# A change to a kernel

A Trainium2 kernel in raw Bass. Each change is traced through the code before it is run; then its result is given, and at the end why.

## The inputs

From the reference program:

~~~python
D_MODEL = 2048
BATCH = 1
SEQ = 256
DEPTH = 1
ATT_HEADS = 16
ATT_KV_HEADS = 2
HEAD_DIM = 64
ATT_WIDTH = ATT_HEADS * HEAD_DIM
KV_WIDTH = ATT_KV_HEADS * HEAD_DIM
GROUP = ATT_HEADS // ATT_KV_HEADS
WINDOW = 128
BLOCK = 128
ROT_DIM = HEAD_DIM // 4
ROPE_THETA = 500000.0
HG_HEADS = 8
HG_EXPAND = 128
HG_HEAD_V = 128
HG_F_WIDTH = HG_HEADS * HG_EXPAND
HG_V_WIDTH = HG_HEADS * HG_HEAD_V
CHUNK = 64
N_LB = DEPTH + 1
FFN_HIDDEN = ((8 * D_MODEL // 3 + 255) // 256) * 256
N_MOD = 6
IN_COLS = ATT_WIDTH + 2 * KV_WIDTH + 2 * HG_F_WIDTH + 2 * HG_V_WIDTH + 2 * D_MODEL
EPS = 1e-6
PLE_DIM = 256
ATT_HEAD_DIM = 64
ATT_WIDTH_2 = D_MODEL // 2
ATT_HEADS_2 = ATT_WIDTH_2 // ATT_HEAD_DIM
BAND_CHUNKS = 9
MAX_REL_DIST = 256
GLA_HEADS = 4
GLA_WIDTH = D_MODEL // 2
GLA_DV = GLA_WIDTH // GLA_HEADS
GLA_KEY_WIDTH = GLA_WIDTH // 2
GLA_DK = GLA_KEY_WIDTH // GLA_HEADS
GLA_GATE_RANK = 16
GLA_GATE_TAU = 16.0
MIX_WIDTH = ATT_WIDTH_2 + GLA_WIDTH
D_FF = 5632
CONV_WIDTH = 3
def setup_inputs(seed=0):
    out = dict(first_inputs(seed))
    for name, value in second_inputs(seed + 1).items():
        if name != "x":
            out[name + "_2"] = value
    return out
def setup_inputs(seed=0):
    import zlib
    import numpy as np
    out = dict(_drawn_inputs(seed))
    spreads = {}
    factors = {'attn_sinks': 2.68,
     'hg_lower_bounds': 3.502,
     'gla_norm_w_2': 3.563,
     'b_ffn_conv_2': 4.668,
     'norm_ple_w_2': 27.221,
     'att_rel_bias_2': 3.854}
    for name, (base, spread) in spreads.items():
        noise = np.random.default_rng([zlib.crc32(name.encode()), seed]).standard_normal(out[name].shape)
        drawn = base * np.exp(spread * noise) if base else spread * noise
        out[name] = __import__('jax').numpy.asarray(drawn.astype(out[name].dtype))
    for name, factor in factors.items():
        out[name] = (out[name] * factor).astype(out[name].dtype)
    return out
~~~

## The kernel

This version passes the check below. Parts that the changes do not touch are left out, as marked.

~~~python
from contextlib import ExitStack, contextmanager
import numpy as np
import concourse.bass as bass
from concourse import mybir
from concourse.alu_op_type import AluOpType as ALU
ACT = mybir.ActivationFunctionType
AX_X = mybir.AxisListType.X
F32 = mybir.dt.float32
F32R = mybir.dt.float32r
I32 = mybir.dt.int32
P = 128
TOK = 256
TT = TOK // P
D = 2048
KD = D // P
COLS = 512
# ... lines 17 to 55 left out
class Phase:
    def __init__(self, plan, iters, groups, mod=None, quarters=False, pair0=0):
# ... lines 58 to 115 left out
        plan.fill = [a + iters * b for a, b in zip(plan.fill, per)]
        self.q0, self.qper = list(plan.q), [0, 0]
        self.pair, self.use = [], []
# ... lines 119 to 124 left out
        plan.q = [a + iters * b for a, b in zip(plan.q, self.qper)]
# ... lines 126 to 130 left out
        after = self.split_turn
# ... lines 132 to 158 left out
    def free(self, i, g):
        p = self.pair[g]
        return 1 + self.q0[p] + i * self.qper[p] + self.use[g]
    def freed(self, i, g):
        return self.free(i, g) + 1
# ... lines 164 to 173 left out
        self.up1, self.down1 = [], []
# ... lines 175 to 177 left out
        self.mix_in2 = Phase(self, 1, [full] * 8 + [(KD, RANK)] + [full] * 4
                             + [half] * (D // COLS))
# ... lines 180 to 298 left out
def build_program(nc, a, out):
    plan = Plan()
    bank0, bank_full0 = bank_bases(plan)
    with ExitStack() as ctx:
# ... lines 303 to 305 left out
        def sem(name):
            if name not in sems:
                sems[name] = ctx.enter_context(nc.semaphore(name))
            return sems[name]
        X0 = -(-nc.sbuf_base // 32) * 32
        x = sb("x", [P, TT, D])
        tokbuf = sb("tokbuf", [P, TT, D])
        h_both = sb("h_both", [P, 2, KD, TOK], F32R)
        h_hi, h_lo = h_both[:, 0, :, :], h_both[:, 1, :, :]
# ... lines 315 to 323 left out
        mod_cols = sb("mod_cols", [P, 5 * KD])
        a_cols = sb("a_cols", [P, 2, KD])
# ... lines 326 to 330 left out
        stats = sb("stats", [P, 8, 4])
# ... lines 332 to 349 left out
        def place(name, kb, shape, dt=F32):
            size = 4
            for n in shape[1:]:
                size *= n
            assert kb * 1024 + size <= ARENA_KB * 1024, name
            return nc.alloc_sbuf_tensor_at(name, shape, dt, offset=ARENA0 + int(kb * 1024))
# ... lines 356 to 393 left out
        junk0 = place("junk0", 58, [P, D])
        junk = place("junk", 50, [P, D])
# ... lines 396 to 423 left out
        p_lo = place("p_lo", 64, [P, PLE // P, TOK], F32R)
        junk_p = place("junk_p", 0, [P, D])
        proj = place("proj", 8, [P, 4, TT, COLS])
# ... lines 427 to 432 stand in the diff
        psum = [pairs[:, 2 * n:2 * n + 2, :] for n in range(2)]
        bank = ctx.enter_context(nc.psum_tensor("bank", [P, 4, COLS], F32))
        whole = tmp[:].rearrange("p t b c -> p t (b c)")
        conv_in = tmp[:].rearrange("p a b t -> p (a b) t")
        merged_att = [tokbuf[:, :, 0:COLS], tokbuf[:, :, COLS:2 * COLS], merged_2[:],
# ... lines 438 to 440 left out
        psum_free = [sem("psum_free0"), sem("psum_free1")]
# ... lines 442 to 462 left out
        def mod_of(ph):
            return next(x[1] for x in MODS if x[0] is ph)
        def mod_column(ph, i, n):
            return MOD_COLUMNS[mod_of(ph)][n] + i
        def mod_place(ph, n):
            return 0 if ph is plan.mix_in and n < FIRST_PLACE else 1
        def mod_buffer(ph, n):
            return n % 2 if ph.buffers == 2 else 0
        def mod_bias_uses(ph, i, n):
            first, per = [0, 0], [0, 0]
            for other, *_ in MODS:
# ... lines 474 to 476 left out
                if other is ph:
# ... lines 478 to 541 left out
        def mod_pe(pe, ph, i, g, only=None):
            for n, due in enumerate(ph.sums):
# ... lines 544 to 547 left out
                stage, k = mod_bank(ph, i, n)
                pe.wait_ge(split_lo, ph.mod_done(i, n))
                pe.wait_ge(bank_free[3], fill(stage, 3, k))
# ... lines 551 to 553 left out
                pe.wait_ge(bank_full[3], filled(stage, 3, k))
                pe.sem_inc(sem("mod_summed"), 1)
        def mod_dve(dve, ph, i, g, only=None):
            for n, due in enumerate(ph.sums):
                if (due != g) if only is None else n != only:
                    continue
                stage, k = mod_bank(ph, i, n)
                dve.wait_ge(bank_full[3], filled(stage, 3, k))
# ... lines 562 to 586 left out
        def split_w_lo(dve, ph, i, first, last):
            for idx in range(first, last):
                m, slot, _, _, rs, h, full, ncol = ph.half(i, idx)
                for kind, turn, n, number, inc in ph.vector_items(i, idx):
                    if kind == "mod":
                        add_mod(dve, ph, turn, n, number, inc)
                        continue
                    dve.wait_ge(split_hi, m + 1)
                    nc.vector.tensor_tensor(w_lo[:, slot, :, 0:ncol],
                                            raw[:, rs, 2 * h:2 * h + 2, 0:ncol],
                                            w_hi[:, slot, :, 0:ncol].bitcast(F32),
                                            ALU.subtract).then_inc(split_lo, inc)
        def span(ph, g, final=False, part=None):
# ... lines 600 to 606 left out
        def products(pe, ph, i, g, hi, lo, k_first=0, transposed=False, ready=None,
# ... lines 608 to 611 left out
            if part[0] == 0:
                pe.wait_ge(psum_free[ph.pair[g]], ph.free(i, g))
# ... lines 614 to 705 left out
        def first_h_dve(dve, chain, q):
# ... lines 707 to 729 left out
            nc.vector.tensor_tensor(h_lo[:, 4 * q:4 * q + 4, :], tmp[:].rearrange("p a b t -> p (a b) t"),
                                    h_hi[:, 4 * q:4 * q + 4, :].bitcast(F32), ALU.subtract
                                    ).then_inc(sem("first_lo"), 1)
        def first_h_act(act, q):
            act.wait_ge(sem("first_scaled"), q + 1)
            nc.scalar.activation(h_hi[:, 4 * q:4 * q + 4, :], tmp[:].rearrange("p a b t -> p (a b) t"),
# ... lines 736 to 739 left out
        def transpose_pe(pe, stage, src, tiles, r=None, first=0):
            for b in range(tiles // 2):
                transpose_pair_pe(pe, stage, src, b, r, first)
        def transpose_pair_pe(pe, stage, src, b, r=None, first=0):
            pe.wait_ge(bank_free[b % 4], fill(stage, b % 4, b // 4))
            for k in range(2):
                for t in range(TT):
                    o = bank[:, b % 4, (2 * k + t) * P:(2 * k + t + 1) * P]
                    tile = src[:, t, (first + 2 * b + k) * P:(first + 2 * b + k + 1) * P]
                    if r is None:
                        mm = pe.transpose(o, tile, ident[:])
                    else:
                        mm = pe.matmul(o, tile, diag[:, t, :], start=(k == 0 and t == 0),
                                       stop=(k == 1 and t == 1), skip_group_check=True)
            mm.then_inc(bank_full[b % 4], 1)
        def up_products(pe, ph, i, g, stage, ready=None, part=(0, 8)):
            region = pairs if g == 0 else bank
            if part[0] == 0:
                if g == 0:
                    for n in range(2):
                        pe.wait_ge(psum_free[n], ph.free(i, n))
                else:
                    for b in range(4):
                        pe.wait_ge(bank_free[b], fill(stage, b, i))
            start, stop = (ph.end[g - 1] if g else 0), ph.end[g]
            for idx in range(start + part[0], start + part[1]):
# ... lines 766 to 769 left out
                for kk in range(2):
# ... lines 771 to 773 left out
                    for f in range(4):
                        cols_ = slice(f * P, (f + 1) * P)
                        pe.matmul(region[:, f, :].rearrange("p (s t) -> p s t", s=2),
                                  w_hi[:, slot, kk, cols_], h_both[:, :, k, :], start=first, stop=False,
                                  skip_group_check=True)
# ... lines 779 to 794 stand in the diff
                    split_w_hi(act, between, 0, b - 1, b)
                if shift is not None:
                    act.wait_ge(sem(f"{stage}_scaled"), b + 1)
                    nc.scalar.activation(hi[:, 2 * b:2 * b + 2, :], tmp[:, b % 2, :, :], ACT.Copy
                                         ).then_inc(sem(f"{stage}_hi"), 1)
                    continue
                act.wait_ge(bank_full[b % 4], filled(stage, b % 4, b // 4))
                if gain is None:
                    nc.scalar.activation(hi[:, 2 * b:2 * b + 2, :],
                                         bank[:, b % 4, :].rearrange("p (k t) -> p k t", k=2),
                                         ACT.Copy).then_inc(sem(f"{stage}_hi"), 1)
                    continue
                for k in range(2):
                    f = 2 * b + k
                    nc.scalar.activation(hi[:, f, :], bank[:, b % 4, k * TOK:(k + 1) * TOK],
                                         ACT.Identity, scale=gain[:, f:f + 1]
# ... lines 811 to 817 stand in the diff
                                        hi[:, 2 * b:2 * b + 2, :].bitcast(F32), ALU.subtract
                                        ).then_inc(bank_free[b % 4], 1)
            if shift is not None:
                for b in range(tiles // 2):
                    dve.wait_ge(bank_full[b % 4], filled(stage, b % 4, b // 4))
                    if b >= 2:
                        dve.wait_ge(bank_free[(b - 2) % 4], emptied(stage, (b - 2) % 4, (b - 2) // 4))
                    for k in range(2):
                        f = 2 * b + k
                        ins = nc.vector.tensor_scalar(
                            tmp[:, b % 2, k, :], bank[:, b % 4, k * TOK:(k + 1) * TOK],
                            gain[:, f:f + 1], shift[:, f:f + 1], ALU.mult, ALU.add)
# ... lines 830 to 835 stand in the diff
                if between:
                    split_w_lo(dve, between, 0, 7, 8)
                return
            for b in range(tiles // 2):
                if between and b > 4:
                    split_w_lo(dve, between, 0, b - 1, b)
                if gain is None:
                    dve.wait_ge(sem(f"{stage}_hi"), b + 1)
                    nc.vector.tensor_tensor(lo[:, 2 * b:2 * b + 2, :],
                                            bank[:, b % 4, :].rearrange("p (k t) -> p k t", k=2),
                                            hi[:, 2 * b:2 * b + 2, :].bitcast(F32), ALU.subtract
                                            ).then_inc(bank_free[b % 4], 1)
                    continue
                dve.wait_ge(sem(f"{stage}_hi"), 2 * b + 2)
                for k in range(2):
                    f = 2 * b + k
                    ins = nc.vector.scalar_tensor_tensor(
# ... lines 853 to 858 stand in the diff
            if isinstance(stage, list):
                stage, b = stage[b]
            pe.wait_ge(bank_free[b % 4], emptied(stage, b % 4, b // 4))
        def squares_act(act, src):
            for t in range(TT):
                if t:
                    act.wait_ge(sem("squares"), t)
                nc.scalar.activation(junk0[:], src[:, t, :], ACT.Square,
                                     accum_out=stats[:, 0, t:t + 1]).then_inc(sem("squares"), 1)
        def rms_pool(pool, chain, r):
            pool.wait_ge(sem("squares"), 2 * (r + 1))
            chain(nc.gpsimd.tensor_scalar(stats[:, r, 2:4], stats[:, r, 0:2], 1.0 / D, EPS,
                                          ALU.mult, ALU.add))
            nc.gpsimd.tensor_tensor(stats[:, r, 2:4], stats[:, r, 2:4], minus_half[:, 0:2],
                                    ALU.pow).then_inc(sem("rms"), 1)
        def normed_dve(dve, r):
            dve.wait_ge(sem("rms"), r + 1)
            for t in range(TT):
                nc.vector.tensor_scalar(diag[:, t, :], ident[:], stats[:, r, 2 + t:3 + t], None,
                                        ALU.mult).then_inc(sem("normed"), 1)
        def part_squares_act(act, r, src, sums, c, second=None):
            for t in range(TT):
                if second and t:
                    act.wait_ge(second, 1)
                nc.scalar.activation(junk[:, t * COLS:(t + 1) * COLS], src(t), ACT.Square,
                                     accum_out=sums[:, t, c]).then_inc(sem(f"part_squares{r}"), 1)
                act.wait_ge(sem(f"part_squares{r}"), TT * PART[r] + t + 1)
            PART[r] += 1
        PART = [0] * 8
# ... lines 888 to 911 stand in the diff
                o = bank[:, hh, :]
                rows_ = slice(HD * (h % 2), HD * (h % 2) + HD)
                kk = k[rows_, k_tile(h), :]
# ... lines 915 to 920 left out
        def toep_back(h, n):
            row = toep[:, h, 0:n]
            return bass.AP(tensor=row.tensor, offset=row.offset + n - 1, ap=[row.ap[0], [-1, n]])
        def softmax_dve(dve, chain, r, b, s, mask):
            if r == 1:
                dve.wait_ge(sem("toep_masked"), 1)
            for hh in range(4):
# ... lines 928 to 930 left out
                for t, part in ((0, slice(0, P)), (1, slice(P, 3 * P))):
# ... lines 932 to 943 left out
        def softmax_act(act, r, b, s):
            act.wait_ge(sem(f"attn{r}_max"), b + 1)
            for hh in range(4):
                for t, part in ((0, slice(0, P)), (1, slice(P, 3 * P))):
                    nc.scalar.activation(s[:, hh, part], s[:, hh, part], ACT.Exp,
                                         bias=nmx[:, r, b, t, hh:hh + 1],
                                         accum_out=rsum[:, r, b, t, hh:hh + 1]
# ... lines 951 to 1088 left out
        def recurrence_outputs_dve(dve, r):
# ... lines 1090 to 1101 left out
            nc.vector.tensor_tensor(tokbuf[:, :, D // 2:], junk[:].rearrange("p (t c) -> p t c", t=TT),
                                    tokbuf[:, :, D // 2:], ALU.mult).then_inc(sem(f"heads{r}_ready"), 1)
# ... lines 1104 to 1138 left out
        def gain_of(name):
            return cols[:, ROW[name]:ROW[name] + KD]
# ... lines 1141 to 1156 left out
        def _(sp):
# ... lines 1158 to 1192 left out
            for part, (g0, n) in enumerate(FFN_PARTS):
                load_phase(sp, plan.up1[part], lambda i, g, k0, nk, ncol: cut(
                    W_fi, k0, nk, (i + g0) * COLS + g * FFN, ncol))
                if part == 0:
                    sp.wait_ge(sem("x_ready"), 8)
# ... lines 1198 to 1222 left out
            for t in range(TT):
                for n in range(2):
                    sp.wait_ge(sem(("result0", "result1", "result2")[t + t * n]), 1 if t else n + 1)
                    half = slice(n * D // 2, (n + 1) * D // 2)
                    sp.dma_start(o[:, t, half], tokbuf[:, t, half]).then_inc(sem("stored"), 16)
            sp.wait_ge(sem("stored"), 16 * 2 * TT)
        @block.scalar
        def _(act):
# ... lines 1231 to 1276 left out
            for g in range(4, len(ph.groups)):
                for s, part in enumerate(parts(ph, g)):
# ... lines 1279 to 1295 left out
                    if part[1] == ph.end[g] - (ph.end[g - 1] if g else 0):
                        act.wait_ge(w_used, ph.done(0, g))
                        ps, free = psum[ph.pair[g]], psum_free[ph.pair[g]]
                        if g < 5:
                            nc.scalar.activation(qs[:, 4 * (g - 3):4 * (g - 2), :].rearrange("p h t -> p (h t)"),
                                                 ps[:].rearrange("p b c -> p (b c)"), ACT.Silu
                                                 ).then_inc(free, 1)
                        elif g < 7:
                            nc.scalar.activation(logf[:, 4 * (g - 5):4 * (g - 4), :].rearrange("p h t -> p (h t)"),
                                                 ps[:].rearrange("p b c -> p (b c)"), ACT.Sigmoid
                                                 ).then_inc(free, 1)
                        elif g < 9:
                            nc.scalar.activation(vh[:, :, (g - 7) * COLS:(g - 6) * COLS], ps[:], ACT.Copy
                                                 ).then_inc(free, 1)
                        elif g < 11:
                            nc.scalar.activation(
                                tokbuf[:, :, D // 2 + (g - 9) * COLS:D // 2 + (g - 8) * COLS],
                                ps[:], ACT.Sigmoid).then_inc(free, 1)
                        elif g < 19 and g % 2:
                            if g > 11:
                                act.wait_ge(psum_free[ph.pair[g - 1]], ph.freed(0, g - 1))
                            nc.scalar.activation(sig_a[:], ps[:], ACT.Sigmoid).then_inc(free, 1)
                        elif g < 27 and g % 2:
                            if g > 19:
                                act.wait_ge(psum_free[ph.pair[g - 1]], ph.freed(0, g - 1))
                            nc.scalar.activation(sig_b[:], ps[:], ACT.Sigmoid).then_inc(free, 1)
                        elif g > 26:
# ... lines 1323 to 1328 stand in the diff
                            nc.scalar.activation(q_t[:, 2 * b:2 * b + 2, :],
                                                 bank[:, b, :].rearrange("p (k t) -> p k t", k=2),
                                                 ACT.Copy).then_inc(bank_free[b], 1)
# ... lines 1332 to 1347 left out
                    if at == (19, 0):
                        act.wait_ge(w_used, ph.done(0, 18))
                        act.dma_start(x[:, :, :], a["x"].rearrange("b (t p) d -> p (b t) d", p=P)
                                      ).then_inc(sem("x_again"), 16)
# ... lines 1352 to 1355 left out
                    if at == (26, 0):
                        split_act(act, "merged_a", h_hi, 8)
                    if at == (26, 1):
                        split_act(act, "merged_b", h_hi[:, 8:, :], 4)
# ... lines 1360 to 1366 stand in the diff
                def up1_act(i, begun=0):
                    split_w_hi(act, ph, i, *span(ph, 0, part=(begun, 8)))
                    act.wait_ge(w_used, ph.done(i, 0))
# ... lines 1370 to 1381 left out
                with turns(act, ph.iters) as i:
                    for g in range(2):
                        split_w_hi(act, ph, i, *span(ph, g))
                        if part == 0:
                            act.wait_ge(w_used, ph.done(i, g))
                            nc.scalar.activation(tokbuf[:, :, bass.ds(i * 2 * COLS + g * COLS, COLS)],
                                                 psum[g][:], ACT.Copy).then_inc(psum_free[g], 1)
                        else:
                            act.wait_ge(psum_free[g], ph.freed(i, g))
                            for t in range(TT):
# ... lines 1392 to 1398 stand in the diff
            split_act(act, "norm2", h_hi, KD, gain_of("norm_mix_w_2"), between=plan.mix_in2)
            act.wait_ge(sem("rms"), 5)
            act.dma_start(w_up_g[:], a["w_gla_gate_up_2"][0]).then_inc(sem("w_up_g_full"), 16)
            ph = plan.mix_in2
            for g in range(len(ph.groups)):
                for s, part in enumerate(parts(ph, g)):
# ... lines 1405 to 1420 left out
                    if g <= 12 and s == 2:
                        act.wait_ge(w_used, ph.done(0, g))
                        ps, free = psum[ph.pair[g]], psum_free[ph.pair[g]]
                        flat = ps[:].rearrange("p b (f t) -> p (b f) t", t=TOK)
                        if g < 2:
                            nc.scalar.activation(q2_t[:, 4 * g:4 * g + 4, :], flat, ACT.Copy,
                                                 scale=HD ** -0.5).then_inc(free, 1)
                        elif g < 4:
                            nc.scalar.activation(k2_t[:, 4 * (g - 2):4 * (g - 1), :], flat, ACT.Copy
                                                 ).then_inc(free, 1)
                        elif g < 6:
                            nc.scalar.activation(va[:, :, (g - 4) * COLS:(g - 3) * COLS], ps[:], ACT.Copy
                                                 ).then_inc(free, 1)
                        elif g == 6:
                            nc.scalar.activation(qg[:], flat, ACT.Copy).then_inc(free, 1)
                        elif g == 7:
                            nc.scalar.activation(kg[:], flat, ACT.Copy).then_inc(free, 1)
                        elif g == 8:
                            nc.scalar.activation(lr_tok[:], ps[:, :, 0:RANK], ACT.Copy).then_inc(free, 1)
                        elif g < 11:
                            nc.scalar.activation(
                                tokbuf[:, :, D // 2 + (g - 9) * COLS:D // 2 + (g - 8) * COLS],
                                ps[:], ACT.Silu).then_inc(free, 1)
                        else:
                            act.wait_ge(bank_full[3], filled("attn1_s3", 3))
                            nc.scalar.activation(vg[:, :, (g - 11) * COLS:(g - 10) * COLS], ps[:], ACT.Copy
                                                 ).then_inc(free, 1)
# ... lines 1448 to 1464 left out
            with turns(act, ph.iters) as i:
                for g in range(2):
                    split_w_hi(act, ph, i, *span(ph, g))
                    act.wait_ge(psum_free[ph.pair[g]], ph.freed(i, g))
# ... lines 1469 to 1477 left out
            for part, (g0, n) in enumerate(FFN_PARTS):
# ... lines 1479 to 1507 left out
                with turns(act, ph.iters) as i:
                    for g in range(2):
                        split_w_hi(act, ph, i, *span(ph, g))
                        if part == 1:
                            act.wait_ge(psum_free[g], ph.freed(i, g))
# ... lines 1513 to 1521 left out
            act.wait_ge(psum_free[1], plan.down2[1].freed(1, 1))
# ... lines 1523 to 1552 left out
            for t in range(TT):
# ... lines 1554 to 1562 left out
                nc.scalar.activation(junk_p[:, t * COLS:(t + 1) * COLS], x[:, t, part], ACT.Square,
                                     accum_out=out_sq[:, t, last:last + 1]).then_inc(sem("out_squares"), 1)
            act.wait_ge(sem("rms"), 9)
            act.wait_ge(sem("out_gained"), last + 2)
            half = tokbuf[:, 1, 0:D // 2]
            nc.scalar.activation(half, half, ACT.Identity, scale=stats[:, 7, 3:4]).then_inc(sem("result1"), 1)
        @block.vector
        def _(dve):
# ... lines 1571 to 1586 left out
            nc.vector.tensor_copy(bias_cols[:], bank[:, 0, 0:2 * KD]).then_inc(bank_free[0], 1)
# ... lines 1588 to 1642 left out
            def pick(stage, sc, mask, nbanks):
                for b in range(nbanks):
                    dve.wait_ge(bank_full[b], filled(stage, b))
# ... lines 1646 to 1657 left out
            for g in range(4, len(ph.groups)):
                for s, part in enumerate(parts(ph, g)):
                    at = g, s
                    split_w_lo(dve, ph, 0, *span(ph, g, part=part if at != (30, 2) else (6, 7)))
                    if 12 <= g < 19 and at == (g, 1) and g % 2 == 0:
                        dve.wait_ge(psum_free[ph.pair[g - 1]], ph.freed(0, g - 1))
                        dve.wait_ge(w_used, ph.done(0, g))
                        nc.vector.tensor_tensor(merged_att[(g - 12) // 2], sig_a[:],
                                                psum[ph.pair[g]][:], ALU.mult
                                                ).then_inc(psum_free[ph.pair[g]], 1)
                    if 19 < g < 27 and at == (g, 1) and g % 2 == 0:
                        dve.wait_ge(psum_free[ph.pair[g - 1]], ph.freed(0, g - 1))
# ... lines 1670 to 1672 left out
                        nc.vector.tensor_tensor(part_b[:], sig_b[:], psum[ph.pair[g]][:], ALU.mult
                                                ).then_inc(psum_free[ph.pair[g]], 1)
# ... lines 1675 to 1680 left out
                    if at == (7, 1):
                        for n in (5, 6):
                            dve.wait_ge(psum_free[ph.pair[n]], ph.freed(0, n))
# ... lines 1684 to 1696 left out
                    if at == (10, 1):
                        split_dve(dve, "att0", att_hi, att_lo, ATT_W // P)
# ... lines 1699 to 1724 left out
                    if at == (19, 0):
                        split_dve(dve, "heads0", rec_hi, rec_lo, HG_W // P)
# ... lines 1727 to 1730 left out
                    if at == (26, 0):
                        split_dve(dve, "merged_a", h_hi, h_lo, 8)
                    if at == (26, 1):
                        split_dve(dve, "merged_b", h_hi[:, 8:, :], h_lo[:, 8:, :], 4)
                    if at == (27, 0):
                        split_dve(dve, "merged_c", h_hi[:, 12:, :], h_lo[:, 12:, :], 4)
                    if g > 26 and at == (g, 2):
                        c = g - 27
                        part_ = slice(c * COLS, (c + 1) * COLS)
                        pair, gate_ = ph.pair[g], gate_row[:, part_].unsqueeze(1).to_broadcast([P, TT, COLS])
                        dve.wait_ge(bank_free[3], emptied(f"mod_in{8 + c}", 3))
                        if c < 3:
# ... lines 1743 to 1748 stand in the diff
                                    dve.wait_ge(w_used, ph.done(0, g))
                                else:
                                    dve.wait_ge(sem("part_squares1"), 2 * c + 1)
                                nc.vector.tensor_tensor(tokbuf[:, t, part_], psum[pair][:, t, :], gate_row[:, part_],
                                                        ALU.mult).then_inc(sem("y_gated1"), 1)
            dve.wait_ge(sem("part_squares1"), TT * D // COLS)
# ... lines 1755 to 1765 stand in the diff
                    split_w_lo(dve, ph, i, *span(ph, 0, part=(begun, 8)))
                    dve.wait_ge(sem("gate_low"), g0 + i + 1)
                    nc.vector.tensor_tensor(act_g[:], pairs[:, :, 0:TOK], act_g[:], ALU.add
# ... lines 1769 to 1772 left out
                    split_w_lo(dve, ph, i, *span(ph, 1))
# ... lines 1774 to 1788 left out
                if part == 1:
                    for g in range(2):
                        dve.wait_ge(psum_free[g], plan.down1[0].freed(1, g))
                def down1_dve(i):
                    for g in range(2):
# ... lines 1794 to 1796 left out
                        split_w_lo(dve, ph, i, *span(ph, g, part=(0, last - 2)))
# ... lines 1798 to 1800 left out
                        split_w_lo(dve, ph, i, *span(ph, g, part=(last - 2, last - part)))
                        if part == 1:
                            dve.wait_ge(w_used, ph.done(i, g))
                            y = tokbuf[:, :, bass.ds(i * 2 * COLS + g * COLS, COLS)]
# ... lines 1805 to 1807 left out
                                dve.wait_ge(bank_free[3], emptied("mod_down1", 3, i))
                            nc.vector.tensor_tensor(whole[:], y, psum[g][:], ALU.add).then_inc(psum_free[g], 1)
                            dve.wait_ge(psum_free[g], ph.freed(i, g))
# ... lines 1811 to 1816 stand in the diff
                    with turns(dve, ph.iters) as i:
                        down1_dve(i)
# ... lines 1819 to 1830 stand in the diff
                    at = g, s
                    split_w_lo(dve, ph, 0, *span(ph, g, part=part if g else ((4, 8), (8, 8), (8, 8))[s]))
                    if g > 12 and s == 1:
                        dve.wait_ge(w_used, ph.done(0, g))
                        xs = x[:, :, (g - 13) * COLS:(g - 12) * COLS]
                        nc.vector.tensor_tensor(xs, xs, psum[ph.pair[g]][:], ALU.add
                                                ).then_inc(psum_free[ph.pair[g]], 1)
# ... lines 1838 to 1856 left out
                    if at == (10, 1):
                        split_dve(dve, "att1", att1_hi, att1_lo, A2 // P)
# ... lines 1859 to 1897 left out
            with turns(dve, ph.iters) as i:
                for g in range(2):
# ... lines 1900 to 1902 left out
                    pair = ph.pair[g]
                    nc.vector.tensor_tensor(xs, xs, psum[pair][:], ALU.add).then_inc(psum_free[pair], 1)
# ... lines 1905 to 1957 left out
            for g in range(last):
                split_w_lo(dve, ph, 0, *span(ph, g, True, part=(0 if g else 4, 8)))
                dve.wait_ge(psum_free[g % 2], ph.freed(0, g))
# ... lines 1961 to 1970 left out
            for t in range(TT):
# ... lines 1972 to 1980 left out
                nc.vector.tensor_reduce(stats[:, 7, t:t + 1], out_sq[:, t, :], AX_X, ALU.add
                                        ).then_inc(sem("squares"), 1)
                dve.wait_ge(sem("out_gained"), last + t + 1)
                dve.wait_ge(sem("rms"), 8 + t)
# ... lines 1985 to 1989 left out
        def _(pool):
# ... lines 1991 to 2034 left out
            for g in range(2):
                pool.wait_ge(psum_free[g], plan.first.freed(0, g))
# ... lines 2037 to 2072 left out
            for g in (9, 10):
                pool.wait_ge(psum_free[plan.mix_in.pair[g]], plan.mix_in.freed(0, g))
# ... lines 2075 to 2078 left out
            for n in (2, 3):
                pool.wait_ge(psum_free[plan.mix_in.pair[12 + 2 * n]], plan.mix_in.freed(0, 12 + 2 * n))
                chain(nc.gpsimd.tensor_copy(tokbuf[:, :, n * COLS:(n + 1) * COLS], merged_att[n]))
            pool.wait_ge(psum_free[plan.mix_in.pair[20]], plan.mix_in.freed(0, 20))
            first = tokbuf[:, :, 0:COLS]
            nc.gpsimd.tensor_tensor(first, first, part_b[:], ALU.add).then_inc(sem("merged_sum"), 1)
            for n in range(1, 4):
                g = 20 + 2 * n
                pool.wait_ge(psum_free[plan.mix_in.pair[g]], plan.mix_in.freed(0, g))
# ... lines 2088 to 2093 stand in the diff
                if part:
                    pool.wait_ge(w_used, plan.down1[0].done(1, 1))
                with turns(pool, n) as i:
# ... lines 2097 to 2102 stand in the diff
            pool.wait_ge(bank_free[0], emptied("attn1_v3", 0))
            nc.gpsimd.memset(scores2[:], 0.0).then_inc(sem("scores2_zero"), 1)
            for g in (9, 10):
                pool.wait_ge(psum_free[plan.mix_in2.pair[g]], plan.mix_in2.freed(0, g))
# ... lines 2107 to 2121 left out
            for t in range(TT):
                pool.wait_ge(sem("squares"), 14 + t + 1)
                one = stats[:, 7, 2 + t:3 + t]
                chain(nc.gpsimd.tensor_scalar(one, stats[:, 7, t:t + 1], 1.0 / D, EPS, ALU.mult, ALU.add))
                nc.gpsimd.tensor_tensor(one, one, minus_half[:, 0:1], ALU.pow).then_inc(sem("rms"), 1)
        @block.tensor
        def _(pe):
# ... lines 2129 to 2140 left out
            pe.transpose(bank[:, 0, 0:2 * KD], bias_rows[:], ident[0:2 * KD, 0:2 * KD]
                         ).then_inc(bank_full[0], 1)
            def gram(stage, stationary, moving, nbanks):
                for b in range(nbanks):
                    pe.wait_ge(bank_free[b], fill(stage, b))
                    for n in range(4):
                        z = 4 * b + n
                        part = slice((z % 2) * P, (z % 2 + 1) * P)
# ... lines 2149 to 2153 left out
            transpose_pe(pe, "norm0", x, KD, 0)
            pe.wait_ge(sem("ones_ready"), 1)
            ada_sum_pe(pe, 0)
            for n in range(2):
                pe.wait_ge(psum_free[n], plan.first.free(0, n))
# ... lines 2159 to 2167 left out
            for g in range(4, len(ph.groups)):
                for s, part in enumerate(parts(ph, g)):
# ... lines 2170 to 2178 left out
                    if at in ((5, 0), (5, 1)):
                        pe.wait_ge(sem("roped"), 4)
                        for b in (range(4) if s == 0 else (4,)):
                            name = "rope" if b < 4 else "rope4"
                            pe.wait_ge(bank_free[b % 4], fill(name, b % 4))
                            for n in range(2):
                                for t in range(TT):
                                    pair = 2 * b + n
                                    mm = pe.transpose(
                                        bank[:, b % 4, (2 * n + t) * P:(2 * n + t + 1) * P],
                                        qk_tok[:, t, 2 * pair:2 * pair + 2, :].rearrange("p h d -> p (h d)"),
# ... lines 2190 to 2204 left out
                    if at == (10, 1):
                        pe.wait_ge(bank_free[0], emptied("attn0_v3", 0))
                        transpose_pe(pe, "att0", tokbuf, ATT_W // P)
# ... lines 2208 to 2222 left out
                    if at == (19, 0):
                        pe.wait_ge(sem("heads0_ready"), 1)
                        transpose_pe(pe, "heads0", tokbuf, HG_W // P, first=D // 2 // P)
                    if at == (26, 0):
                        pe.wait_ge(sem("merged_sum"), 2)
                        transpose_pe(pe, "merged_a", tokbuf, 8)
                    if at == (26, 1):
                        pe.wait_ge(sem("merged_sum"), 3)
                        transpose_pe(pe, "merged_b", tokbuf, 4, first=8)
                    if at == (27, 0):
# ... lines 2233 to 2239 stand in the diff
                    up_products(pe, ph, 0, 1, "up1_0")
                with turns(pe, ph.iters, 1 - part) as i:
                    for g in range(2):
                        up_products(pe, ph, i, g, f"up1_{part}")
                ph = plan.down1[part]
                with turns(pe, ph.iters) as i:
                    for g in range(2):
                        last = ph.end[g] - (ph.end[g - 1] if g else 0)
                        products(pe, ph, i, g, hid_hi, hid_lo, hidden=(sem("hid_lo"), g0 + 2, g),
                                 part=(0, last - 2))
                        mod_pe(pe, ph, i, g)
                        products(pe, ph, i, g, hid_hi, hid_lo, hidden=(sem("hid_lo"), g0 + 2, g),
# ... lines 2252 to 2258 stand in the diff
                    if g < 13:
                        products(pe, ph, 0, g, h_hi, h_lo, transposed=g < 4 or g in (6, 7), part=part)
                    else:
                        products(pe, ph, 0, g, att1_hi, att1_lo, ready="att1" if g == 13 else None, part=part)
                    if at == (6, 0):
                        for n in (4, 5):
                            pe.wait_ge(psum_free[ph.pair[n]], ph.freed(0, n))
# ... lines 2266 to 2269 left out
                    if at == (4, 2):
                        for n in range(4):
                            pe.wait_ge(psum_free[ph.pair[n]], ph.freed(0, n))
                    if at in SCORES_2:
                        scores_pe(pe, 1, SCORES_2[at], q2_t, k2_t, lambda h: h // 2)
                    if at == (9, 0):
                        pe.wait_ge(psum_free[ph.pair[8]], ph.freed(0, 8))
# ... lines 2277 to 2292 left out
                    if at == (10, 1):
                        pe.wait_ge(bank_free[0], emptied("attn1_v3", 0))
                        transpose_pe(pe, "att1", tokbuf, A2 // P)
# ... lines 2296 to 2299 left out
                    if at == (13, 0):
                        for n in (11, 12):
                            pe.wait_ge(psum_free[ph.pair[n]], ph.freed(0, n))
# ... lines 2303 to 2307 left out
                    if at == (15, 1):
                        pe.wait_ge(sem("heads1_ready"), 1)
                        transpose_pe(pe, "heads1", tokbuf, GLA_W // P, first=A2 // P)
# ... lines 2311 to 2333 left out
            for n in range(4):
# ... lines 2335 to 2337 left out
                for c in range(2):
                    if k == 0:
                        pe.wait_ge(psum_free[c], ph.free(0, c) + n // 2)
# ... lines 2341 to 2395 left out
~~~

## The check

Each version is built for the chip and then run in the instruction-level simulator with its race detector on. The run must end, and the outputs must be finite and agree with the reference within bounds. A version can fail by a data race, a semaphore race, a deadlock, NaN or inf, wrong values, a read of memory that it has not written, or a refusal by the build. The simulator fills memory that was never written with NaN and refuses most reads of bytes that still belong to an earlier tile.

## Change 1, to the kernel above

~~~diff
--- before.py
+++ after.py
@@ -427,6 +427,9 @@
         sig_p = place("sig_p", 24, [P, 2, TT, COLS])
         out_sq = place("out_sq", 32, [P, TT, D // COLS])
         part_sq = place("part_sq", 49, [P, 2, TT, D // COLS])
+        cross = place("cross", 49.25, [P, TT, D // COLS])
+        new_sq = place("new_sq", 49.5, [P, 4])
+        junk2 = place("junk2", 54, [P, TT, COLS])
         part_sq4 = place("part_sq4", 59, [P, TT, D // COLS])
         out_row = place("out_row", 48, [P, D])
         pairs = ctx.enter_context(nc.psum_tensor("psum", [P, 4, COLS], F32))
@@ -779,16 +782,20 @@
                         mm = pe.matmul(region[:, f, TOK:], w_lo[:, slot, kk, cols_], h_both[:, 0, k, :],
                                        start=False, stop=last, skip_group_check=True)
                 mm.then_inc(w_used, inc)
-        def normed_products(pe, ph, stage, r, transposed=False, up=None):
+        def normed_products(pe, ph, stage, r, transposed=False, up=None, residual=None):
+            def pair(b):
+                if residual is not None:
+                    pe.wait_ge(sem("x_ready"), 8 * residual + 2 * (b // 2 + 1))
+                transpose_pair_pe(pe, stage, x, b, r)
             for b in range(4):
-                transpose_pair_pe(pe, stage, x, b, r)
+                pair(b)
             for h in range(KD // 2):
                 if up:
                     up_products(pe, ph, 0, 0, up, ready=stage, part=(h, h + 1))
                 else:
                     products(pe, ph, 0, 0, h_hi, h_lo, transposed=transposed, ready=stage, part=(h, h + 1))
                 if h < 4:
-                    transpose_pair_pe(pe, stage, x, 4 + h, r)
+                    pair(4 + h)
         def split_act(act, stage, hi, tiles, gain=None, shift=None, between=None):
             for b in range(tiles // 2):
                 if between and b > 4:
@@ -811,7 +818,7 @@
                                          ).then_inc(sem(f"{stage}_hi"), 1)
             if between:
                 split_w_hi(act, between, 0, 7, 8)
-        def split_dve(dve, stage, hi, lo, tiles, gain=None, shift=None, between=None):
+        def split_dve(dve, stage, hi, lo, tiles, gain=None, shift=None, between=None, beside={}):
             def lower(b):
                 dve.wait_ge(sem(f"{stage}_hi"), b + 1)
                 nc.vector.tensor_tensor(lo[:, 2 * b:2 * b + 2, :], tmp[:, b % 2, :, :],
@@ -830,6 +837,8 @@
                     ins.then_inc(sem(f"{stage}_scaled"), 1)
                     if b:
                         lower(b - 1)
+                    if b in beside:
+                        beside[b]()
                     if between and b > 4:
                         split_w_lo(dve, between, 0, b - 1, b)
                 lower(tiles // 2 - 1)
@@ -853,6 +862,8 @@
                         lo[:, f, :], bank[:, b % 4, k * TOK:(k + 1) * TOK], gain[:, f:f + 1],
                         hi[:, f, :].bitcast(F32), ALU.mult, ALU.subtract)
                 ins.then_inc(bank_free[b % 4], 1)
+                if b in beside:
+                    beside[b]()
             if between:
                 split_w_lo(dve, between, 0, 7, 8)
         def tile_ready(pe, stage, b):
@@ -888,24 +899,31 @@
         def part_sums_dve(dve, r, sums):
             dve.wait_ge(sem(f"part_squares{r}"), TT * D // COLS)
             nc.vector.tensor_reduce(stats[:, r, 0:2], sums, AX_X, ALU.add).then_inc(sem("squares"), 2)
-        def residual_dve(dve, chain, r):
+        def cross_dve(dve, chain, c):
+            part = slice(c * COLS, (c + 1) * COLS)
+            for t in range(TT):
+                chain(nc.vector.scalar_tensor_tensor(junk2[:, t, :], x[:, t, part], 2.0, tokbuf[:, t, part],
+                                                     ALU.mult, ALU.mult, accum_out=cross[:, t, c:c + 1]))
+        def new_squares_dve(dve, chain, r):
+            dve.wait_ge(sem(f"part_squares{r + 1}"), TT * D // COLS)
+            chain(nc.vector.tensor_reduce(new_sq[:, 0:2], part_sq[:, 1], AX_X, ALU.add))
+            nc.vector.tensor_reduce(new_sq[:, 2:4], cross[:], AX_X, ALU.add).then_inc(sem("squares"), 2)
+        def new_squares_pool(pool, chain, r):
+            pool.wait_ge(sem("squares"), 2 * (r + 2))
+            pool.wait_ge(sem("rms"), r + 1)
+            q, s = stats[:, r + 1, 0:2], stats[:, r, 2:4]
+            chain(nc.gpsimd.tensor_tensor(q, new_sq[:, 0:2], s, ALU.mult))
+            chain(nc.gpsimd.tensor_tensor(q, q, new_sq[:, 2:4], ALU.add))
+            chain(nc.gpsimd.tensor_tensor(q, q, s, ALU.mult))
+            chain(nc.gpsimd.tensor_tensor(q, q, stats[:, r - 1, 0:2], ALU.add))
+            chain(nc.gpsimd.tensor_scalar(q, q, 0.0, None, ALU.max))
+        def residual_dve(dve, r, c):
             dve.wait_ge(sem("rms"), r + 1)
-            for c in range(D // COLS):
-                for t in range(TT):
-                    part = slice(c * COLS, (c + 1) * COLS)
-                    nc.vector.scalar_tensor_tensor(x[:, t, part], tokbuf[:, t, part], stats[:, r, 2 + t:3 + t],
-                                                   x[:, t, part], ALU.mult, ALU.add
-                                                   ).then_inc(sem("x_ready"), 1)
-            part_sums_dve(dve, r + 1, part_sq[:, 1])
-        def residual_squares_act(act, r):
-            for c in range(D // COLS):
-                for t in range(TT):
-                    act.wait_ge(sem("x_ready"), 8 * (r // 2) + 2 * c + t + 1)
-                    part = slice(c * COLS, (c + 1) * COLS)
-                    nc.scalar.activation(junk[:, t * COLS:(t + 1) * COLS], x[:, t, part], ACT.Square,
-                                         accum_out=part_sq[:, 1, t, c:c + 1]
-                                         ).then_inc(sem(f"part_squares{r + 1}"), 1)
-                    act.wait_ge(sem(f"part_squares{r + 1}"), TT * c + t + 1)
+            for t in range(TT):
+                part = slice(c * COLS, (c + 1) * COLS)
+                nc.vector.scalar_tensor_tensor(x[:, t, part], tokbuf[:, t, part], stats[:, r, 2 + t:3 + t],
+                                               x[:, t, part], ALU.mult, ALU.add
+                                               ).then_inc(sem("x_ready"), 1)
         def scores_pe(pe, r, b, q, k, k_tile):
             for hh in range(4):
                 h = 4 * b + hh
@@ -1323,6 +1341,12 @@
                             part_squares_act(act, 1, lambda t: ps[:, t, :], part_sq[:, 0],
                                              slice(g - 27, g - 26),
                                              second=sem("y_gated1") if g == 30 else None)
+                            if g < 30:
+                                act.wait_ge(free, ph.freed(0, g))
+                            else:
+                                act.wait_ge(sem("y_gated1"), 2)
+                            part_squares_act(act, 2, lambda t: tokbuf[:, t, (g - 27) * COLS:(g - 26) * COLS],
+                                             part_sq[:, 1], slice(g - 27, g - 26))
                     if at == (5, 0):
                         for b in range(4):
                             act.wait_ge(bank_full[b], filled("rope", b))
@@ -1360,7 +1384,6 @@
                     if at == (27, 0):
                         split_act(act, "merged_c", h_hi[:, 12:, :], 4)
             split_w_hi(act, plan.up1[0], 0, 3, 4)
-            residual_squares_act(act, 1)
             split_act(act, "norm1", h_hi, KD, a_cols[:, 1, :], mod_cols[:, 3 * KD:4 * KD], between=plan.up1[0])
             for part, (g0, n) in enumerate(FFN_PARTS):
                 ph = plan.up1[part]
@@ -1392,7 +1415,13 @@
                                 nc.scalar.activation(junk[:, t * COLS:(t + 1) * COLS], whole[:, t, :], ACT.Square, accum_out=part_sq[:, 0, t, bass.ds(i * 2 + g, 1)]
                                                      ).then_inc(sem("part_squares3"), 1)
                             act.wait_ge(sem("part_squares3"), 2 * (2 * i + g + 1))
-            residual_squares_act(act, 3)
+                            act.wait_ge(sem("y_gated"), 2 * i + g + 1)
+                            for t in range(TT):
+                                nc.scalar.activation(junk[:, t * COLS:(t + 1) * COLS],
+                                                     tokbuf[:, t, bass.ds(i * 2 * COLS + g * COLS, COLS)], ACT.Square,
+                                                     accum_out=part_sq[:, 1, t, bass.ds(i * 2 + g, 1)]
+                                                     ).then_inc(sem("part_squares4"), 1)
+                            act.wait_ge(sem("part_squares4"), 2 * (2 * i + g + 1))
             act.dma_start(toep[:], bass.AP(tensor=bias_tab.tensor, offset=DIST - (P - 1),
                                            ap=[[1, P], [2 * DIST + 1, ATT_H], [1, TOK]])
                           ).then_inc(sem("toep_full"), 16)
@@ -1743,6 +1772,9 @@
                             dve.wait_ge(sem("part_squares1"), 2 * (c + 1))
                             nc.vector.tensor_tensor(tokbuf[:, :, part_], psum[pair][:], gate_, ALU.mult
                                                     ).then_inc(psum_free[pair], 1)
+                            dve.wait_ge(psum_free[pair], ph.freed(0, g))
+                            dve.wait_ge(sem("x_again"), 16)
+                            cross_dve(dve, chain, c)
                         else:
                             for t in (1, 0):
                                 if t:
@@ -1755,11 +1787,14 @@
             dve.wait_ge(sem("y_gated1"), 2)
             dve.sem_inc(psum_free[pair], 1)
             part_sums_dve(dve, 1, part_sq[:, 0])
-            split_w_lo(dve, plan.up1[0], 0, 3, 4)
-            dve.wait_ge(sem("x_again"), 16)
-            residual_dve(dve, chain, 1)
+            cross_dve(dve, chain, 3)
+            new_squares_dve(dve, chain, 1)
+            for c in range(2):
+                residual_dve(dve, 1, c)
             normed_dve(dve, 2)
-            split_dve(dve, "norm1", h_hi, h_lo, KD, a_cols[:, 1, :], mod_cols[:, 3 * KD:4 * KD], between=plan.up1[0])
+            split_dve(dve, "norm1", h_hi, h_lo, KD, a_cols[:, 1, :], mod_cols[:, 3 * KD:4 * KD], between=plan.up1[0],
+                      beside={1: lambda: residual_dve(dve, 1, 2), 2: lambda: split_w_lo(dve, plan.up1[0], 0, 3, 4),
+                              3: lambda: residual_dve(dve, 1, 3)})
             for part, (g0, n) in enumerate(FFN_PARTS):
                 ph = plan.up1[part]
                 def up1_dve(i, begun=0):
@@ -1811,6 +1846,10 @@
                             nc.vector.tensor_tensor(
                                 y, whole[:], gate_row[:, bass.ds(i * 2 * COLS + g * COLS, COLS)].unsqueeze(1)
                                 .to_broadcast([P, TT, COLS]), ALU.mult).then_inc(sem("y_gated"), 1)
+                            dve.wait_ge(sem("y_gated"), 2 * i + g + 1)
+                            if i + g == 2:
+                                part_sums_dve(dve, 3, part_sq[:, 0])
+                            cross_dve(dve, chain, 2 * i + g)
                             if i + g < 2:
                                 split_w_lo(dve, ph, i, *span(ph, g, part=(last - 1, last)))
                 if part == 0:
@@ -1819,12 +1858,13 @@
                 else:
                     for i in range(ph.iters):
                         down1_dve(i)
-            part_sums_dve(dve, 3, part_sq[:, 0])
-            split_w_lo(dve, plan.mix_in2, 0, 3, 4)
-            dve.wait_ge(sem("y_gated"), 4)
-            residual_dve(dve, chain, 3)
+            new_squares_dve(dve, chain, 3)
+            for c in range(2):
+                residual_dve(dve, 3, c)
             normed_dve(dve, 4)
-            split_dve(dve, "norm2", h_hi, h_lo, KD, gain_of("norm_mix_w_2"), between=plan.mix_in2)
+            split_dve(dve, "norm2", h_hi, h_lo, KD, gain_of("norm_mix_w_2"), between=plan.mix_in2,
+                      beside={1: lambda: residual_dve(dve, 3, 2), 2: lambda: split_w_lo(dve, plan.mix_in2, 0, 3, 4),
+                              3: lambda: residual_dve(dve, 3, 3)})
             ph = plan.mix_in2
             for g in range(len(ph.groups)):
                 for s, part in enumerate(parts(ph, g)):
@@ -2088,6 +2128,7 @@
                 now = tokbuf[:, :, n * COLS:(n + 1) * COLS]
                 nc.gpsimd.tensor_tensor(now, now, part_b[:], ALU.add).then_inc(sem("merged_sum"), 1)
             rms_pool(pool, chain, 1)
+            new_squares_pool(pool, chain, 1)
             rms_pool(pool, chain, 2)
             for part, (g0, n) in enumerate(FFN_PARTS):
                 ph = plan.up1[part]
@@ -2097,6 +2138,7 @@
                     pool.wait_ge(sem("hid_product"), g0 + i + 2)
                     split_hidden(pool, i, g0, "hid")
             rms_pool(pool, chain, 3)
+            new_squares_pool(pool, chain, 3)
             rms_pool(pool, chain, 4)
             pool.wait_ge(sem("toep_full"), 16)
             nc.gpsimd.memset(toep[0:CHUNK, :, 0:CHUNK], NEG).then_inc(sem("toep_masked"), 1)
@@ -2233,7 +2275,7 @@
                         pe.wait_ge(sem("merged_sum"), 4)
                         transpose_pe(pe, "merged_c", tokbuf, 4, first=12)
             pe.wait_ge(sem("normed"), 4)
-            normed_products(pe, plan.up1[0], "norm1", 2, up="up1_0")
+            normed_products(pe, plan.up1[0], "norm1", 2, up="up1_0", residual=0)
             for part, (g0, n) in enumerate(FFN_PARTS):
                 ph = plan.up1[part]
                 if part == 0:
@@ -2252,7 +2294,7 @@
                                  part=(last - 2, last))
             pe.wait_ge(sem("normed"), 6)
             ph = plan.mix_in2
-            normed_products(pe, ph, "norm2", 4, transposed=True)
+            normed_products(pe, ph, "norm2", 4, transposed=True, residual=1)
             for g in range(1, len(ph.groups)):
                 for s, part in enumerate(parts(ph, g)):
                     at = g, s
~~~

### Trace

1. The diff, in order.
- New places: `cross` at 49.25 KB (32 B), `new_sq` at 49.5 KB (16 B), `junk2` at 54 KB (4096 B).
- `normed_products`: waits on `x_ready` before each transpose pair.
- `split_dve`: `beside` callbacks in both branches.
- `residual_dve` handles one column block; `residual_squares_act` goes; `cross_dve`, `new_squares_dve` and `new_squares_pool` are new.
- ACT, groups 27 to 30: squares of gated `tokbuf` into `part_sq[:, 1]`, counted by `part_squares2`.
- ACT, `down1[1]`: the same under `part_squares4`, after `y_gated`.
- DVE: `cross_dve` after each gating; residuals c=2,3 and weight split 3 move into the norm split.
- Pool: a new statistic before `rms_pool` 2 and 4.
- PE: `residual=0` and `residual=1`.

2. Do the new places collide with their printed neighbours? `part_sq` has 2·2·4 floats, so it covers 49 KB to 49 KB+64 B. `cross` begins at +256 B, `new_sq` at +512 B, and `junk` at 50 KB. `junk` is 8 KB, 50 to 58, so `junk2` is its upper half. The ACT squares of groups 27 to 30 and of `down1[1]` write only `junk[:, t * COLS:(t + 1) * COLS]`, t=0,1, which is 50 to 54. `out_row` overlaps `junk2` but is a later-phase place. The other arena places are left out, so nothing printed conflicts.

3. Is the algebra right? For s = `stats[:, r, 2:4]`, the pool forms ((Y·s + C)·s) + X, with Y the squares of gated y, C = Σ2xy and X = `stats[:, r - 1, 0:2]`. That equals |x + s·y|², matching `tokbuf * s + x`. For r=1, X is row 0, filled by `squares_act` and untouched by `rms_pool`, which writes only columns 2:4. For r=3, X is row 2, the pool's own result. `cross` sums within each [128, 512] call, one per t and c, so all eight columns exist before the reduce. That the accumulator sums rests on the builder's `accum_out`; the printed lines do not show otherwise, and the operands are fp32 SBUF.

4. Who orders the pool's reads? `squares` reads 2 after norm0, 4 after `part_sums_dve` 1, and 6 after `new_squares_dve`. The pool waits 4, then `2 * (r + 2)` = 6, and `rms_pool` 2 waits 6. In the second round the counts are 8, 10, 10. The `rms` waits are 2 and 4, matching those increments. Both DVE increments come from one strict FIFO engine with chained work between. The first reduce of `new_sq` is chained before the incrementing one. The pool's five operations are chained, so `rms_pool` reads finished bytes. The later constant 14 still holds, because the replaced reduce also added 2.

5. Groups 27 to 30. At g=27 ACT squares PSUM (`part_squares1` 1, 2); DVE waits for 2, gates and increments `psum_free`. ACT waits `freed(0, 27)`, then squares `tokbuf` (`part_squares2` 1, 2, with `PART[2]`=0). DVE waits the same value and `x_again` 16, then runs `cross_dve` 0. At g=28 the counts are 4 and 4. At g=30 DVE gates t=1 after ACT's second use rule and t=0 after `part_squares1` 7; ACT waits `y_gated1` 2, then reaches `part_squares2` 8. `cross_dve` 3 follows DVE's own `y_gated1` wait. Every `junk` rewrite by ACT follows a wait for its predecessor.

6. Can ACT's new wait at g=27 to 29 lock against DVE? DVE needs ACT's high splits for the same part at most, and DVE's gate sits at s=2, where ACT evacuates. The exact lines 1279 to 1295 are left out. DVE's `bank_free[3]` wait concerns mod work that DVE itself must have split by that position, so ACT's later splits are not required. No cycle appears.

7. Norm1, traced. DVE does residual c=0,1, giving `x_ready` 4, then `normed`. PE pairs 0,1 wait 2 and pairs 2,3 wait 4. Pair b covers columns 256b to 256b+255, so c=b//2 is the right block. Product h=0 needs tile 0, released by `lower(0)` at b=1. Pair 4 waits 6; `beside[1]` raises it at b=1 without needing bank 0 refilled. `beside[2]` splits weight 3, which product h=3 needs; ACT split its high half before `split_act`. `beside[3]` raises 8 for pairs 6 and 7, the last trips. DVE b=4 then waits for pair 4, which needs only product 0. Weight 4 comes at b=5, needing pair 5 and products 0 and 1. The order closes.

8. Norm2 takes the gain branch. `beside` runs after each b, and counts are 10, 12, 14, 16 with `8 * residual`. Pair 4 waits for bank 0, emptied at b=0, and 14, raised at b=1. Weight 3 arrives at b=2. No cycle there either.

9. `down1[1]`. `down1_dve(i)` uses Python integers for this part, so `i + g == 2` holds only at (1, 1), after all eight `part_squares3` increments can occur. `cross_dve` gets c=0,1,2,3. ACT waits `y_gated` 1 to 4 and `part_squares4` 2 to 8; DVE's gating needs no later ACT work, since ACT splits its whole span first. `new_squares_dve` waits 8. For part 0, under `turns`, the added lines are inside `if part == 1`.

10. What went with `residual_squares_act`? ACT no longer waits for `x_ready` 8 and 16. `split_act` still reaches the last tile only after pair 7, hence after 8 or 16, so `w_up_g` and later `tokbuf` writes stay ordered. The `toep` load is different: it now starts after `part_squares4` 8, while DVE may still run `cross_dve` 3 and the reduce of `part_sq`. If `toep`, 16 KB, lay over `junk2`, `cross` or `part_sq`, that would race. Its place is left out. The FFN's PE reads are finished, since `y_gated` 4 follows `w_used`. This remains an open risk, not a finding.

11. The count of 8 that SP's `x_ready` wait needs is now reached during norm1. By then DVE has finished its `tokbuf`, `cross` and gate reads, so a load behind it is still protected from those reads.

12. Weighing: counts, block mapping and weight order all close. The riskiest printed access is PE's transpose of partly updated `x`, closed by `pe.wait_ge(sem("x_ready"), 8 * residual + 2 * (b // 2 + 1))`. Hidden placement of `toep` and of arena tenants near 54 KB leaves some chance of a race. The forecast is that the version passes.

Verdict before the run: it passes the check (chance of passing: 75 in 100).

### Result

The version passed the check. It also gave the right result on a Trainium2 chip.

## Why change 1 passed

A near version failed with a data race:

~~~text
RaceCondition: Single-core race (core 0)
READ(stats) without proper synchronization with prior op WRITE(stats) which is Pool instruction #87, but this READ is only synchronized with Pool instructions through #86.
Prior Instruction I-9310 :  PL TensorTensor wait:S[pool_order]>=45 out=[dt.float32@stats_set+6:[[32, 128], [1, 2]]] in=[dt.float32@stats_set+6:[[32, 128], [1, 2]], dt.float32@minus_half_set:[[16, 128], [1, 2]]] op=AluOpType.pow  update:S[rms]++1
[cut]
~~~

From that version to this one:

~~~diff
--- before.py
+++ after.py
@@ -911,4 +911,5 @@
         def new_squares_pool(pool, chain, r):
             pool.wait_ge(sem("squares"), 2 * (r + 2))
+            pool.wait_ge(sem("rms"), r + 1)
             q, s = stats[:, r + 1, 0:2], stats[:, r, 2:4]
             chain(nc.gpsimd.tensor_tensor(q, new_sq[:, 0:2], s, ALU.mult))
~~~

The version holds because every new reader waits for its writer, including a reader behind its writer on the same Pool queue. In `rms_pool` the last operation, the `ALU.pow` into `stats[:, r, 2:4]`, is not wrapped in `chain`; its completion is signalled only by `.then_inc(sem("rms"), 1)`. `new_squares_pool` then reads those bytes as `s`. The wait on `squares` counts ACT's first squares and DVE's reductions and says nothing about this `pow`.

The line that keeps it right is `pool.wait_ge(sem("rms"), r + 1)`: 2 for r=1 and 4 for r=3, exactly the counts after `rms_pool` 1 and 3. The near version lacks it. Its message names I-9310, a `pow` with output `stats_set+6` and `update:S[rms]++1`. Rows of `stats` have four elements, so offset 6 is row 1, columns 2 and 3, which fits r=1. The reader is cut off; likely it is the first chained multiply by `s`.

The deciding rule comes from the message: a Pool read is synchronised only through #86 while the write is #87, so queue order does not count. The Trainium skill's GPSIMD page names the chip hazard for reads of partitions that a different core wrote. Whether this same-partition pair would go wrong on a chip is not run.

The trace in hindsight. The forecast was right. Step 4 comes nearest to deciding it: it matches the `rms` waits 2 and 4 to their increments, but never says that the unchained `pow` makes them necessary. Step 12 names PE's `x_ready` wait as the riskiest place instead.

Step 5 is false in "DVE gates t=1 after ACT's second use rule". At g=30 DVE gates t=1 after `dve.wait_ge(w_used, ph.done(0, g))`, and ACT's t=1 square waits for `y_gated1` 1, the reverse order.

Steps 2, 6 and 10 leaned on left-out lines. The pass settles, for the simulator, the doubts about arena tenants near `junk2`, the lock in groups 27 to 29, and the earlier `toep` load.

To carry over. When a change adds a Pool read of a value that an earlier Pool instruction wrote, find which semaphore that writer's completion increments and check that the reader waits for it, or is otherwise synchronised with Pool instructions through that writer; a chain whose last waited increment comes from before the writer does not cover it.
